# A change to a kernel

A Trainium2 kernel in raw Bass. Each change is traced through the code before it is run; then its result is given, and at the end why.

## The inputs

From the reference program:

~~~python
D_MODEL = 1024
BATCH = 1
SEQ = 1024
DEPTH = 1
CTX_LEN = 256
GRID_W = 64
N_MOD = 6
EPS = 1e-6
GLA_HEADS = 4
GLA_DK = 64
GLA_DV = 128
GLA_LR = 16
GLA_TAU = 16.0
GLA_CHUNK = 64
ML_HEADS = 4
ML_DH = 128
ML_CHUNK = 64
CONV_K = 3
N_GROUPS = 4
EXP_PER_GROUP = 8
N_EXPERTS = N_GROUPS * EXP_PER_GROUP
TOP_K = 2
D_EXPERT = 512
MOE_BLOCK = 128
GLA_QK_W = GLA_HEADS * GLA_DK
GLA_V_W = GLA_HEADS * GLA_DV
ML_W = ML_HEADS * ML_DH
MIX_W = GLA_V_W + ML_W
IN_SPLITS = (GLA_QK_W, GLA_QK_W, GLA_V_W, GLA_V_W, 2 * GLA_LR, 2 * ML_W, ML_W, ML_W, 2 * ML_HEADS, 2 * ML_HEADS)
IN_W = sum(IN_SPLITS)
D_MIX = 1024
HG_HEADS = 4
HG_KDIM = 128
HG_VDIM = 128
HG_WIDTH = HG_HEADS * HG_VDIM
HG_CHUNK = 64
SW_HEADS = 4
SW_HDIM = 64
SW_WIDTH = SW_HEADS * SW_HDIM
SW_PATTERNS = ((128, 1), (512, 4), (2048, 16))
SW_BLOCK = 128
RK_HEADS = 4
RK_HDIM = 64
RK_WIDTH = RK_HEADS * RK_HDIM
RK_DECAY_LORA = 64
RK_AAA_LORA = 64
RK_MV_LORA = 32
RK_GATE_LORA = 128
RK_GN_EPS = 64e-5
D_FF = 2816
def setup_inputs(seed=0):
    out = dict(first_inputs(seed))
    for name, value in second_inputs(seed + 1).items():
        if name != "x":
            out[name + "_2"] = value
    return out
def setup_inputs(seed=0):
    import zlib
    import numpy as np
    out = dict(_drawn_inputs(seed))
    spreads = {}
    factors = {'ml_conv_b': 8.0,
     'ml_i_b': 32.304,
     'ml_norm_g': 3.135,
     'router_group_b': 3.39,
     'router_expert_b': 4.132,
     'norm_mix_g_2': 3.732,
     'norm_ffn_g_2': 14.378,
     'norm_ple_g_2': 200.0,
     'final_norm_g_2': 22.097,
     'hgrn_gnorm_g_2': 25.276,
     'rwkv_w2_2': 8.0,
     'rwkv_a0_2': 4.74,
     'rwkv_a2_2': 4.954,
     'rwkv_k_k_2': 17.669,
     'rwkv_k_a_2': 3.34,
     'rwkv_ln_w_2': 200.0,
     'rwkv_ln_b_2': 200.0,
     'ffn_conv_b_2': 14.155,
     'ple_gate_2': 22.36,
     'p_2': 8.0,
     'ple_proj_2': 8.0}
    for name, (base, spread) in spreads.items():
        noise = np.random.default_rng([zlib.crc32(name.encode()), seed]).standard_normal(out[name].shape)
        drawn = base * np.exp(spread * noise) if base else spread * noise
        out[name] = jnp.asarray(drawn.astype(out[name].dtype))
    for name, factor in factors.items():
        out[name] = (out[name] * factor).astype(out[name].dtype)
    return out
~~~

## The kernel

This version passes the check below. Parts that the changes do not touch are left out, as marked.

~~~python
from contextlib import ExitStack, contextmanager
from dataclasses import dataclass
import math
import numpy as np
import concourse.bass as bass
from concourse import mybir
F32 = mybir.dt.float32
I32 = mybir.dt.int32
F32R = mybir.dt.float32r
ALU = mybir.AluOpType
ACT = mybir.ActivationFunctionType
AX = mybir.AxisListType
P = 128
# ... lines 14 to 25 left out
NE, EPG, NG, DE = 32, 8, 4, 512
BR = 64
NBLK = 2 * T // BR + NE
NFF = 2816
def constants():
# ... lines 31 to 61 left out
    mult = one((dist >= 0) & (dist <= 128)) + one((dist >= 0) & (dist % 4 == 0) & (dist <= 512)) \
# ... lines 63 to 73 left out
    at, const = pack(parts)
    return at, const, pack(wide)[1]
class Count:
    def __init__(self, eng, sem, base=0, n=0):
        self.eng, self.sem, self.base, self.n = eng, sem, base, n
# ... lines 79 to 88 left out
        self.const_at, self.const_dram, self.wide_dram = const_at, const, wide
        self.scratch = {}
        self.nsem = 0
    def sb(self, name, shape, dt=F32, stack=None, fill=True, packed=0):
        on = stack or self.stack
        tensor = on.enter_context(self.nc.sbuf_tensor(name, shape, dt))
        odd = -(math.prod(shape[1:]) + packed) % 64
        if odd and fill:
            on.enter_context(self.nc.sbuf_tensor(name + "_fill", [shape[0], odd], dt))
        return tensor
# ... lines 99 to 107 left out
    def sem(self, name):
        self.held.append(self.nc.alloc_semaphore(name))
        return self.held[-1]
# ... lines 111 to 130 left out
    def __init__(self, K, st, g, NR, homes=None):
        self.K, self.g, self.NR, self.NW = K, g, NR, 512
# ... lines 133 to 183 left out
    K.const = K.sb("const", [P, K.const_dram.shape[1]], fill=False)
    K.vec_tiles = -(-sum(n for _, n in VECS) // P)
    K.cols = K.sb("cols", [P, K.vec_tiles * P])
    K.modcols = K.sb("modcols", [P, 64])
    K.col_at, at = {}, 0
    for name, n in VECS:
        K.col_at[name] = at
        at += n
def stage_enter(K):
# ... lines 193 to 199 left out
    with K.stage() as st:
# ... lines 201 to 208 left out
        s_front, s_rows, s_cond, s_tc, s_zero, s_sil, s_vec = (K.sem(f"enter_{x}") for x in ("const", "rows", "cond", "cond_turned", "zero", "silu", "vec_turned"))
# ... lines 210 to 221 left out
        with nc.Block() as block:
            @block.sync
            def _(sp):
                sp.dma_start(crow[0:8, :], flat_rows(A["c"], P)).then_inc(s_cond, 16)
                sp.dma_start(crow[8:16, :], flat_rows(A["c_ctx"], P)).then_inc(s_cond, 16)
                sp.dma_start(K.const[:, front:], K.const_dram[:, front:]).then_inc(s_front, 16)
# ... lines 228 to 341 left out
def half_norm(K, st, name, src, dst, gain, h, pm, ring=None, rstd=None):
# ... lines 343 to 374 left out
def stage_norm(K, name, src, dst, ntok, gain, shift=None, scale=None, requests=None):
# ... lines 376 to 463 left out
def stage_gemm_f(K, name, groups, src, ntok, whole=None, residual=None, gcol=None, ctx=None, beside=None, first=None, following=None):
    npair = sum(g[1] for g in groups) // (2 * P)
    NT = ntok // BANK
    with K.stage() as st:
        U = range(2)
# ... lines 469 to 476 left out
        s_w, s_wh, s_wl, s_o, s_mm, s_ev = ([K.sem(f"{name}_{x}{u}") for u in U] for x in ("w", "wh", "wl", "o", "mm", "ev"))
# ... lines 478 to 573 left out
def stage_gemm_t(K, name, groups, toks, bufs=2, ready=None, outs=None):
# ... lines 575 to 581 left out
        s_o = [K.sem(f"{name}_o{i}") for i in range(NB)]
# ... lines 583 to 637 left out
def stage_project(K, tiles):
    nc, A = K.nc, K.A
    rows_dram, gate_dram = K.dram("ml_rows", [2, 2, 4, TALL]), K.dram("ml_gates", [2, 2, 4, TALL])
    NT, NH = len(tiles), T // BANK
# ... lines 642 to 644 left out
    with K.stage() as st:
        U = range(2)
        sb = lambda n, shape: K.sb(f"in1_{n}", shape, stack=st, fill=False)
# ... lines 648 to 658 left out
        s_w, s_wh, s_wl, s_o, s_mm, s_ev = ([K.sem(f"in1_{x}{u}") for u in U] for x in ("w", "wh", "wl", "o", "mm", "ev"))
        s_zero, s_smm, s_sev, s_rest = (K.sem(f"in1_small_{x}") for x in ("zero", "mm", "evicted", "const_rest"))
        s_up, s_gst, s_gin, s_lg, s_lb, s_la, s_lf, s_lst, s_cc, s_sum = (K.sem(f"in1_{x}") for x in ("up", "gates_stored", "gates_in", "logits", "biased", "log1p", "logdecay", "decay_stored", "columns_copied", "decay_sums"))
        s_ga, s_gv, s_gv0, s_end, s_chain, s_mp, s_mcol, s_ex, s_col, s_rows = (
            K.sem(f"in1_g_{x}") for x in ("act", "vec", "cleared", "ends", "chain", "mprev", "mprev_col", "exp", "cols", "rows_stored"))
# ... lines 664 to 676 left out
        with nc.Block() as block:
            @block.gpsimd
            def _(pool):
# ... lines 680 to 689 left out
                pool.dma_start(K.const[:, 0:front], K.const_dram[:, 0:front]).then_inc(s_rest, 16)
# ... lines 691 to 700 left out
                def decays(ns):
                    for n in ns:
                        pool.wait_ge(s_lf, n + 1)
# ... lines 704 to 722 left out
            def _(pe):
# ... lines 724 to 753 left out
                def sums():
                    pe.wait_ge(s_rest, 16)
                    pe.wait_ge(s_lf, NCH)
# ... lines 757 to 788 left out
            def _(dve):
# ... lines 790 to 800 left out
                def log_decay(n):
                    dve.wait_ge(s_la, 3 * n + 3)
                    dve.scalar_tensor_tensor(la[:, n, :], la[:, n, :], 0.0, le[n % 2], ALU.min, ALU.subtract).then_inc(s_lf, 1)
# ... lines 804 to 886 left out
            def _(act):
# ... lines 888 to 902 left out
                def log1p(n):
                    act.wait_ge(s_lb, n + 1)
                    if n >= 2:
                        act.wait_ge(s_lf, n - 1)
# ... lines 907 to 945 left out
def stage_values(K, name, groups, gkT, toks):
# ... lines 947 to 949 left out
    R, W, NB, NR, NC, NK = 16, 64, 4, 3, D // P, 4
# ... lines 951 to 954 left out
    with K.stage() as st:
        U = range(2)
        sb = lambda n, shape: K.sb(f"{name}_{n}", shape, stack=st)
# ... lines 958 to 964 left out
        s_w, s_o = [K.sem(f"{name}_w{i}") for i in range(NR)], [K.sem(f"{name}_o{i}") for i in range(NB)]
        s_in, s_cs = ([K.sem(f"{name}_{n}{u}") for u in U] for n in ("conv_in", "conv_stored"))
        s_z, s_wh, s_wl, s_mm, s_ev, s_tap, s_ctx, s_act, s_t, s_tc, s_ts, s_gk = (K.sem(f"{name}_{n}") for n in (
            "zero", "wh", "wl", "mm", "ev", "taps", "ctx_taps", "silu", "turned", "rows", "rows_stored", "gkeys"))
        stored = [0] * NB
        with nc.Block() as block:
            @block.gpsimd
            def _(pool):
                for u in U:
                    pool.memset(img[u][:], 0.0).then_inc(s_z, 1)
                    pool.memset(row[u][:], 0.0).then_inc(s_z, 1)
            @block.sync
            def _(sp):
# ... lines 978 to 985 left out
                def image(j):
                    u, c = j % 2, slice(tile(j) * P, tile(j) * P + P)
                    if j < 2:
                        sp.wait_ge(s_z, 4)
# ... lines 990 to 1129 left out
def stage_gla(K):
# ... lines 1131 to 1145 left out
    with K.stage() as st:
# ... lines 1147 to 1152 left out
        att = sbn("att", [P, 4, P])
# ... lines 1154 to 1156 left out
        pa = [K.ps(f"gla_att{d}", [P, 4, P], st) for d in D2]
# ... lines 1158 to 1161 left out
        s_init, s_ecol, s_dec, s_exp, s_qa, s_kake, s_qs, s_att, s_m, s_o, s_su, s_S, s_first, s_second = (K.sem(f"gla_{x}") for x in (
# ... lines 1163 to 1168 left out
        with nc.Block() as block:
            @block.sync
            def _(sp):
                for k in range(NU):
                    b, at = k % NB, scan(k) * P
                    if k >= NB:
                        sp.wait_ge(s_su, k - NB + 1)
# ... lines 1176 to 1191 left out
            def _(pool):
                for u in D2:
                    pool.memset(qa[u][:], 0.0).then_inc(s_init, 1)
                for k in range(NU):
# ... lines 1196 to 1198 left out
                    if k >= 2:
                        pool.wait_ge(s_su, k - 1)
# ... lines 1201 to 1206 left out
            def _(pe):
# ... lines 1208 to 1216 left out
                def scores(k):
# ... lines 1218 to 1220 left out
                    if nx(k) > 2:
                        pe.wait_ge(s_m, nx(k) - 2)
# ... lines 1223 to 1227 left out
                for k, (j, d) in enumerate(units):
# ... lines 1229 to 1235 left out
                    if k:
                        pe.wait_ge(s_S, k)
# ... lines 1238 to 1240 left out
                    mm.then_inc(s_su, 1)
                    if isx(k):
                        pe.wait_ge(s_m, nx(k))
# ... lines 1244 to 1247 left out
                        for h in range(4):
                            pe.matmul(po[u][:, h, :], v[b][:, h, :], att[u][:, h, :], start=True, stop=False)
# ... lines 1250 to 1292 left out
            def _(dve):
                for d in D2:
                    dve.memset(S[d][0][:], 0.0).then_inc(s_init, 1)
                    dve.memset(att[d][:], 0.0).then_inc(s_init, 1)
                    m = K.c(f"tri{d}").unsqueeze(1).to_broadcast([P, 4, P])
                    dve.tensor_copy(mask[d][:], m).then_inc(s_init, 1)
                dve.wait_ge(s_init, 8)
# ... lines 1300 to 1310 left out
                def masked(k):
# ... lines 1312 to 1315 left out
                    dve.copy_predicated(att[u][:], mask[d][:], pa[u][:]).then_inc(s_m, 1)
# ... lines 1317 to 1322 left out
                for k, (j, d) in enumerate(units):
# ... lines 1324 to 1327 left out
                    dve.wait_ge(s_su, k + 1)
                    if j >= 1 and isx(k - 2):
                        dve.wait_ge(s_o, nx(k - 2))
                    if j >= 1:
                        dve.wait_ge(s_S, k - 1)
# ... lines 1333 to 1335 left out
                    ins.then_inc(s_S, 1)
# ... lines 1337 to 1347 left out
def stage_mlstm(K):
# ... lines 1349 to 1351 left out
    NB, NU_, NCX, AHEAD = 2, 4, NCTX // P, 3
# ... lines 1353 to 1361 left out
    with K.stage() as st:
# ... lines 1363 to 1383 left out
        s_init, s_mask, s_kw, s_qk, s_dx, s_qw, s_pr, s_su, s_S, s_nd, s_den, s_o, s_sum, s_ft = (K.sem(f"ml_{x}") for x in (
            "init", "masked", "kw", "qk", "exp", "qw", "probs", "su", "S", "num_den", "den", "o", "sum", "oF_turned"))
# ... lines 1386 to 1394 left out
        with nc.Block() as block:
            @block.sync
            def _(sp):
# ... lines 1398 to 1406 left out
                def decays_in(k):
                    b, d = k % NB, units[k][1]
                    if k >= NB:
                        sp.wait_ge(s_S, k - NB + 1)
# ... lines 1411 to 1413 left out
                def masks(k):
# ... lines 1415 to 1420 left out
                for k in range(NU):
# ... lines 1422 to 1424 left out
                    if k + 2 < NU and isx(k + 2):
                        masks(k + 2)
            @block.gpsimd
            def _(pool):
                for d in D2:
                    pool.memset(S[d][0][:], 0.0).then_inc(s_init, 1)
                pool.memset(va[:, :, :, P:VW], 1.0).then_inc(s_init, 1)
# ... lines 1432 to 1436 left out
                for k, (j, d) in enumerate(units):
                    b = k % NB
                    pool.wait_ge(*here(k))
                    if k >= 2:
                        pool.wait_ge(s_su, k - 1)
# ... lines 1442 to 1453 left out
            def _(pe):
# ... lines 1455 to 1462 left out
                pe.wait_ge(s_init, 3)
                for k, (j, d) in enumerate(units):
# ... lines 1465 to 1468 left out
                    pe.wait_ge(s_init, 3)
                    pe.wait_ge(s_kw, k + 1)
                    if k:
                        pe.wait_ge(s_S, k)
                    for h in range(4):
                        mm = pe.matmul(head(psu, h), kw[d][:, h, :], va[:, c, h, :], start=True, stop=True)
                    mm.then_inc(s_su, 1)
# ... lines 1476 to 1522 left out
            def _(dve):
# ... lines 1524 to 1534 left out
                dve.wait_ge(s_init, 3)
                for k, (j, d) in enumerate(units):
# ... lines 1537 to 1546 left out
                    dve.wait_ge(s_su, k + 1)
                    if k:
                        dve.wait_ge(s_S, k)
# ... lines 1550 to 1553 left out
                    ins.then_inc(s_S, 1)
# ... lines 1555 to 1561 left out
def stage_out(K, name, w, x, tiles, gcol=None, part=None):
    NR, NF, NV, NG, AHEAD = 3, 3, 4, 3, 2
# ... lines 1564 to 1569 left out
    with K.stage() as st:
        U = range(2)
        wt = [K.sb(f"{name}_w{u}", [P, KT, P], stack=st)[:] for u in U]
        wh, wl = ([K.sb(f"{name}_{n}{u}", [P, KT, P], stack=st) for u in range(NF)] for n in ("wh", "wl"))
# ... lines 1574 to 1578 left out
        before = lambda n: [m for m in range(n) if slot(m) == slot(n)]
        pm = [K.ps(f"{name}_ps{u}", [P, 2, BANK], st) for u in range(NF)]
# ... lines 1581 to 1585 left out
        s_w, s_v, s_g, s_o = ([K.sem(f"{name}_{n}{u}") for u in range(m)] for n, m in (("w", 3), ("value_in", NV), ("gate_in", NG), ("mm", NF)))
        s_ev = [K.sem(f"{name}_ev{u}") for u in range(NF)]
# ... lines 1588 to 1594 left out
        steps = lambda i: sum({"ready": 0, "join": 1, "group": 2}[t.kind] for t in tiles[:i])
        with K.nc.Block() as block:
# ... lines 1597 to 1673 left out
            def _(pe):
# ... lines 1675 to 1693 left out
                def product(n, i, first, last):
                    k = tiles[i].k
                    for h in U:
                        t = slice(h * BANK, (h + 1) * BANK)
                        mm = matmul3(pe, pm[n % NF][:, h, :], (wh[n % NF][:, k, :], wl[n % NF][:, k, :]), (x[0][:, k, t], x[1][:, k, t]),
                                     start=first, stop=last)
                    if last:
                        mm.then_inc(s_o[n % NF], 1)
# ... lines 1702 to 1705 left out
                for i in range(N):
# ... lines 1707 to 1709 left out
                    for n in range(NF):
# ... lines 1711 to 1713 left out
                for n in range(NF, N):
                    pe.wait_ge(s_wl, n + 1)
                    pe.wait_ge(s_ev[n % NF], n // NF)
# ... lines 1717 to 1723 left out
            def _(dve):
                def weights(n):
                    dve.wait_ge(s_w[slot(n)], 16 * (len(before(n)) + 1))
                    if n >= NF:
                        dve.wait_ge(s_o[n % NF], n // NF)
                    split(dve, wt[slot(n)], wh[n % NF][:], wl[n % NF][:], s_wh, n + 1).then_inc(s_wl, 1)
                def added(n):
                    dve.wait_ge(s_o[n % NF], n // NF + 1)
                    r = K.hF[:, n, :]
                    if gcol is None:
                        dve.tensor_tensor(r, whole(pm[n % NF]), r, ALU.add).then_inc(s_ev[n % NF], 1)
                    else:
                        dve.scalar_tensor_tensor(r, whole(pm[n % NF]), gcol[:, n:n + 1], r, ALU.mult, ALU.add).then_inc(s_ev[n % NF], 1)
# ... lines 1737 to 1759 left out
                for n in range(NF):
# ... lines 1761 to 1768 left out
                for n in range(N):
                    if n + NF < N:
                        weights(n + NF)
# ... lines 1772 to 1789 left out
    K.mixstack = K.stack.enter_context(ExitStack())
    K.csil = K.sb("cond_silu", [P, 8, 2], stack=K.mixstack, fill=False)
    K.mlcol = K.sb("ml_cols", [P, 3, 2, NCH, 4], stack=K.mixstack, fill=False)
    K.ecol = K.sb("gla_decay_cols", [P, 2 * NCH, 2, 2], stack=K.mixstack, fill=False)
    K.gains = K.sb("n1_gains", [P, 2, KT], stack=K.mixstack, packed=16 + 24 * NCH + 8 * NCH)
# ... lines 1795 to 1803 left out
        K.x, K.ctx = pair("hN", T), pair("ctxN", NCTX)
# ... lines 1805 to 1819 left out
    K.mixF = K.sb("mixF", [P, KT, T], stack=K.mixstack)
# ... lines 1821 to 1828 left out
def stage_route(K):
    nc, A = K.nc, K.A
    xrows = K.dram("moe_x", [T, D])
    NT, NU = T // P, 2 * T // P
    NL = NG + NE
    NS, FAR = NBLK + 2, 65536.0
    with K.stage() as st:
        sb = lambda n, shape, dt=F32: K.sb(f"route_{n}", shape, dt, stack=st)
        rw, rb, lg = K.route_w, K.route_b, sb("logits", [P, NT, NL])
        lgt = sb("logits_t", [NL, 2, BANK])
        NR = 4
# ... lines 1840 to 1848 left out
        ends, seat = sb("ends", [NE, NS]), sb("seat", [NE, NE])
# ... lines 1850 to 1852 left out
        low, high = sb("low", [P, NU, P]), sb("high", [P, NU, NS])
        owner = sb("owner", [P, NS])
        far, wrap, yf, side = sb("far", [P, NS]), sb("wrap", [P, NS]), sb("slot", [P, NS]), sb("side", [P, 1])
# ... lines 1856 to 1858 left out
        pl = pm[:, 0:NT * NL].rearrange("p (t n) -> p t n", n=NL)
        pc, pv = pm[:, NT * NL:NT * NL + NE], pm[:, NT * NL + NE:NT * NL + NE + NS]
        pr = K.ps("route_rank", [P, NU, NE], st)
        ppos, pbase, ptab, pown = pl2[0][:, 0:NE], pl2[1][:, 0:NE], pt[0][:, 0, 0:2 * NE], pt[1][:, 0, 0:NS]
# ... lines 1863 to 1865 left out
        s_lt, s_lc, s_lg, s_t, s_tc, s_step, s_ex, s_oh, s_rank, s_tot, s_hot, s_slot = (
            K.sem(f"route_{x}") for x in ("logits_t", "logits_copied", "logits", "turned", "copied", "step", "exp", "onehot", "rank",
# ... lines 1868 to 1871 left out
        tok = lambda h: slice(64 * h, 64 * h + NL)
        with nc.Block() as block:
# ... lines 1874 to 1895 left out
            def _(pe):
# ... lines 1897 to 1906 left out
                for i in range(NT):
                    h = i // 4
                    mm = pe.transpose(pl[:, i, :], lgt[:, h, (i % 4) * P:(i % 4 + 1) * P], K.c("ident")[0:NL, 0:NL])
# ... lines 1910 to 1951 left out
            def _(dve):
# ... lines 1953 to 1980 left out
                def bounds():
# ... lines 1982 to 1986 left out
                    step(dve.tensor_scalar(ends[:], iota[e, 0:NS], endc, None, ALU.is_ge))
# ... lines 1988 to 1994 left out
                step(dve.tensor_tensor(lg[:], pl, rb[:].unsqueeze(1).to_broadcast([P, NT, NL]), ALU.add))
                gl, el = lg[:, :, 0:NG], lg[:, :, NG:NL]
# ... lines 1997 to 2041 left out
                step(dve.tensor_tensor(high[:], iota[:, 0:NS].unsqueeze(1).to_broadcast([P, NU, NS]), bc(hi, NS), ALU.is_equal))
                step(dve.tensor_tensor(high[:], high[:], bc(K.c("assigned"), NS), ALU.mult))
# ... lines 2044 to 2087 left out
        U = range(2)
        sb = lambda n, shape, dt=F32: K.sb(f"exp_{n}", shape, dt, stack=st)
# ... lines 2090 to 2095 left out
        pt, pu, ph, py = (K.ps(f"exp_{n}", [P, *shape], st) for n, shape in (
            ("turn", [KT // 2, P]), ("up", [2, FH]), ("turn_h", [KE // 2, P]), ("down", [BANK])))
# ... lines 2098 to 2280 left out
def stage_combine(K, x, gcol, g1, g2):
    nc = K.nc
    yb = K.scratch["moe_y"]
    NT, NB, NQ = T // P, 3, 4
    QT = T // NQ
    with K.stage() as st:
        U = range(2)
        sb = lambda n, shape: K.sb(f"comb_{n}", shape, stack=st)
# ... lines 2289 to 2295 left out
        s_m, s_w, s_t, s_h, s_gn, s_sq, s_st, s_ln, s_rt, s_x, s_hi, s_lo = (K.sem(f"comb_{n}") for n in (
            "second", "sum", "turned", "added", "gains", "squares", "means", "log", "root", "normed", "hi", "lo"))
        s_first = K.sem("comb_next_w")
        cols = lambda t, q: t[:, :, q * QT:(q + 1) * QT]
        with nc.Block() as block:
# ... lines 2301 to 2311 left out
            def _(act):
                def weighted(i):
                    act.wait_ge(s_g[1][i % NB], 16 * (i // NB + 1))
                    act.activation(a[1][i % NB][:], a[1][i % NB][:], ACT.Copy, scale=K.moe_w[:, 1, i:i + 1]).then_inc(s_m, 1)
# ... lines 2316 to 2347 left out
            def _(dve):
                def summed(i):
                    u = i % NB
                    dve.wait_ge(s_g[0][u], 16 * (i // NB + 1))
                    dve.wait_ge(s_m, i + 1)
# ... lines 2353 to 2423 left out
    K.moe_w = K.sb("moe_w", [P, 2, T // P], stack=plan)
    K.moe_xi, K.moe_yi = (K.sb(f"moe_{x}_rows", [P, NBLK + 2], I32, stack=plan) for x in "xy")
    K.blk_at, K.blk_of = K.sb("blk_at", [P, NE + 1], I32, stack=plan), K.sb("blk_of", [P, NBLK + 2], I32, stack=plan)
    K.blk_seen = K.sb("blk_seen", [P, NBLK + 2], I32, stack=plan)
    K.blk_slot, K.expert_of = K.sb("blk_slot", [P, NBLK + 2], I32, stack=plan), K.sb("expert_of", [P, NE], I32, stack=plan)
    with ExitStack() as weights:
        K.exp_down = K.sb("exp_w_raw_down", [P, 2 * (NCHUNK - KT), 2 * DE], stack=weights)
        K.exp_up = K.sb("exp_w_raw_up", [P, KT, 2 * DE], stack=weights)
        K.exp_raw = [K.exp_up[:, c, :] for c in range(KT)] + [K.exp_down[:, c, :] for c in range(NCHUNK - KT)]
        K.hN = K.sb("hN2", [P, KT, T], stack=weights)
        K.exp_rows = K.sb("exp_rows", [P, D // 2], stack=weights)
        K.s_rows = K.nc.alloc_semaphore("exp_rows_in")
        with ExitStack() as norm:
            K.route_w, K.route_b = K.sb("route_w", [P, KT, NG + NE], stack=norm), K.sb("route_b", [P, NG + NE], stack=norm)
            def requests(sp, s_in):
                for n, w, b in ((slice(0, NG), "router_group_w", "router_group_b"), (slice(NG, NG + NE), "router_expert_w", "router_expert_b")):
                    sp.dma_start(K.route_w[:, :, n], K.A[w][0].rearrange("(k p) n -> p k n", p=P)).then_inc(s_in, 16)
                    sp.dma_start(K.route_b[:, n], K.A[b][0].partition_broadcast(P)).then_inc(s_in, 16)
                for c in range(NEARLY):
                    request_expert(K, sp, K.exp_raw[c], c % NCHUNK, c // NCHUNK, s_in)
                sp.wait_ge(s_in, 16 * (4 + NEARLY))
            stage_norm(K, "n2", K.hF, K.hN, T, g("norm2_g"), shift=mc[:, 24:32], scale=mc[:, 32:40], requests=requests)
            stage_route(K)
        stage_experts(K)
    x = tuple(K.sb(f"hN3_{n}", [P, KT, T], stack=K.mixer_norm) for n in ("hi", "lo"))
    K.root1 = K.sb("root1", [P, T], stack=K.mixer_norm)
    K.in2_raw = [K.sb(f"in2_w{u}", [P, KT, P], stack=K.mixer_norm) for u in range(2)]
    stage_combine(K, x, mc[:, 40:48], g("final_norm_g"), g("norm_mix_g_2"))
    return x
HQ, HF_, HI, HG, BQ, BK, BV, CIN = 0, 512, 1024, 1536, 2048, 2304, 2560, 2816
LEVELS = (1, 2, 4, 8, 16, 32, 64)
def stage_hgrn(K):
    nc = K.nc
# ... lines 2457 to 2463 stand in the diff
        U = range(2)
        sb = lambda n, shape: K.sb(f"hg_{n}", shape, stack=st)
        two = lambda n, shape: [sb(f"{n}{u}", shape) for u in U]
        x, q, vt = two("f_raw", [P, T]), two("q", [P, T]), two("iT", [P, NC, P])
# ... lines 2468 to 2483 stand in the diff
            def _(sp):
                for h in range(H):
                    w, rows = h % 2, slice(h * P, (h + 1) * P)
                    if h >= 2:
                        sp.wait_ge(s_b, h - 1)
                    sp.dma_start(x[w][:], fF[rows, :]).then_inc(s_x[w], 16)
                    if h >= 2:
                        sp.wait_ge(s_o, NC * (h - 1))
                    sp.dma_start(q[w][:], qF[rows, :]).then_inc(s_qv[w], 16)
                    sp.dma_start(vt[w][:], vT[:, rows].rearrange("(c t) v -> t c v", t=P)).then_inc(s_qv[w], 16)
            @block.gpsimd
            def _(pool):
                pool.memset(reset[:], 1.0).then_inc(s_z, 1)
                pool.wait_ge(s_z, 1)
                pool.memset(chunks(reset[:])[:, :, 0:1], 0.0).then_inc(s_z, 1)
                for h in range(H):
                    for n in U:
                        pool.wait_ge(s_oc, 2 * h + n + 1)
                        pool.dma_start(out[h * P:(h + 1) * P, n * BANK:(n + 1) * BANK], od[n][:]).then_inc(s_st[n], 16)
# ... lines 2503 to 2505 left out
            def _(act):
                act.preload_act_table_set("natural_log_exp_and_others")
                def log1p(h):
                    act.wait_ge(s_x[h % 2], 16 * (h // 2 + 1))
                    if h:
                        act.wait_ge(s_lf, h)
                    step = Count(act, s_ls, 0, 3 * h)
# ... lines 2513 to 2515 left out
                def level(h, n):
                    act.wait_ge(s_d, 2 * (NL * h + n + 1))
                    act.activation(lev[h % 2][:, n, :], lev[h % 2][:, n, :], ACT.Exp).then_inc(s_e, 1)
                def keys_turned(h, n):
                    act.wait_ge(s_kt, 2 * h + n + 1)
                    if h >= 2:
                        act.wait_ge(s_su, nS(NC * (h - 1)))
                    act.activation(keT[h % 2][:, n * HALF:(n + 1) * HALF, :], pt[:], ACT.Copy).then_inc(s_ktc, 1)
                def prelude(h, s):
                    if s == 1:
                        act.wait_ge(s_nlk, h + 1)
                        if h >= 2:
                            act.wait_ge(s_lv, NC * (h - 1))
                        act.activation(k[h % 2][:], nlk[:], ACT.Exp, scale=-1.0).then_inc(s_k, 1)
                        act.wait_ge(s_b, h + 1)
                        if h >= 2:
                            act.wait_ge(s_S, nS(NC * (h - 1)))
                        act.activation(eb[h % 2][:], b[:], ACT.Exp).then_inc(s_eb, 1)
                        level(h, 0)
                        level(h, 1)
                    elif 2 <= s < NL:
                        level(h, s)
                        if s == 2:
                            act.wait_ge(s_kd, h + 1)
                            act.activation(ke[:], ke[:], ACT.Exp).then_inc(s_ke, 1)
                        if s in (4, 5):
                            keys_turned(h, s - 4)
                def copied(h, n):
# ... lines 2544 to 2546 left out
                    act.activation(od[n][:], po[n][:].rearrange("p c t -> p (c t)"), ACT.Copy).then_inc(s_oc, 1)
                log1p(0)
                for s in range(NC):
                    prelude(0, s)
                log1p(1)
                for h in range(H):
                    for c in range(NC):
# ... lines 2554 to 2559 left out
                        if c == 6 and h + 2 < H:
                            log1p(h + 2)
                copied(H - 1, 1)
            @block.vector
            def _(dve):
                def diffs(h, n):
                    L = LEVELS[n]
                    bs, ns, d = span(b[:], L), span(nb[:], L), span(lev[h % 2][:, n, :], L)
                    ref = bs[:, :, 0, L - 1:L].to_broadcast([P, T // (2 * L), L])
                    dve.tensor_tensor(d[:, :, 0, :], ref, ns[:, :, 0, :], ALU.add).then_inc(s_d, 1)
                    dve.tensor_tensor(d[:, :, 1, :], bs[:, :, 1, :], ref, ALU.subtract).then_inc(s_d, 1)
                def scaled(h, n):
                    L = LEVELS[n]
                    d = span(lev[h % 2][:, n, :], L)
                    dve.wait_ge(s_e, NL * h + n + 1)
                    dve.tensor_tensor(d[:, :, 1, :], d[:, :, 1, :], span(q[h % 2][:], L)[:, :, 1, :], ALU.mult).then_inc(s_qm, 1)
                def prelude(h, s):
                    w = h % 2
                    if s == 0:
                        dve.wait_ge(s_ls, 3 * h + 3)
                        if h:
                            dve.wait_ge(s_k, h)
                        dve.scalar_tensor_tensor(nlk[:], x[w][:], 0.0, le[:], ALU.max, ALU.add).then_inc(s_nlk, 1)
                        dve.scalar_tensor_tensor(x[w][:], x[w][:], 0.0, le[:], ALU.min, ALU.subtract).then_inc(s_lf, 1)
                        if h:
                            dve.wait_ge(s_eb, h)
                        dve.wait_ge(s_lf, h + 1)
                        dve.tensor_tensor_scan(b[:], reset[:], x[w][:], 0.0, ALU.mult, ALU.add).then_inc(s_b, 1)
                    elif s == 1:
                        dve.wait_ge(s_b, h + 1)
                        dve.scalar_tensor_tensor(nb[:], nlk[:], -1.0, b[:], ALU.mult, ALU.subtract).then_inc(s_nb, 1)
                        if h >= 2:
                            dve.wait_ge(s_lv, NC * (h - 1))
                        dve.wait_ge(s_nb, h + 1)
                        diffs(h, 0)
                        diffs(h, 1)
                    elif s == 2:
                        diffs(h, 2)
                        if h:
                            dve.wait_ge(s_kt, 2 * h)
                        last = chunks(b[:])[:, :, P - 1:P].to_broadcast([P, NC, P])
                        dve.tensor_tensor(chunks(ke[:]), last, chunks(nb[:]), ALU.add).then_inc(s_kd, 1)
                    elif s < NL:
                        diffs(h, s)
                        if s == 3:
                            dve.wait_ge(s_qv[w], 32 * (h // 2 + 1))
                            scaled(h, 0)
                        scaled(h, s - 2)
                        if s == 5:
                            dve.wait_ge(s_eb, h + 1)
                            if h >= 2:
                                dve.wait_ge(s_o, NC * (h - 1))
                            dve.tensor_tensor(qb[w][:], q[w][:], eb[w][:], ALU.mult).then_inc(s_qb, 1)
# ... lines 2613 to 2627 stand in the diff
                            if u:
                                dve.wait_ge(s_o, u)
                            dve.tensor_copy(S[0][:], psu[:]).then_inc(s_S, 1)
                        else:
                            dve.wait_ge(s_S, nS(u))
                            dve.scalar_tensor_tensor(S[c % 2][:], S[(c - 1) % 2][:], eb[h % 2][:, c * P + P - 1:c * P + P], psu[:],
                                                     ALU.mult, ALU.add).then_inc(s_S, 1)
                    if h + 1 < H:
                        prelude(h + 1, c)
            @block.tensor
            def _(pe):
                def turn(h, n):
                    pe.wait_ge(s_ke, h + 1)
                    if h or n:
                        pe.wait_ge(s_ktc, 2 * h + n)
                    for c in range(HALF):
                        mm = pe.transpose(pt[:, c, :], ke[:, (n * HALF + c) * P:(n * HALF + c + 1) * P], K.c("ident"))
                    mm.then_inc(s_kt, 1)
                def scores(u):
                    h, c = u // NC, u % NC
                    w, t = h % 2, slice(c * P, (c + 1) * P)
                    if c == 0:
                        pe.wait_ge(s_k, h + 1)
# ... lines 2651 to 2660 stand in the diff
                        pe.wait_ge(s_ktc, 2 * h + 2)
                    if u:
                        pe.wait_ge(s_S, nS(u))
                    pe.matmul(psu[:], keT[h % 2][:, c, :], vt[h % 2][:, c, :], start=True, stop=True).then_inc(s_su, 1)
                def output(u):
                    h, c = u // NC, u % NC
                    o = po[c // HALF][:, c % HALF, :]
                    if c % HALF == 0 and h:
                        pe.wait_ge(s_oc, 2 * (h - 1) + c // HALF + 1)
                    pe.wait_ge(s_m, u + 1)
                    for n in range(NS):
                        mm = pe.matmul(o, vt[h % 2][:, c, :], att[u % 2][:, n, :], start=n == 0, stop=n == NS - 1 and c == 0)
                    if c:
                        pe.wait_ge(s_S, nS(u))
                        pe.wait_ge(s_qb, h + 1)
                        mm = pe.matmul(o, S[(c - 1) % 2][:], qb[h % 2][:, c * P:(c + 1) * P], start=False, stop=True)
                    mm.then_inc(s_o, 1)
                turn(0, 0)
                turn(0, 1)
# ... lines 2680 to 2690 left out
def stage_windows(K):
# ... lines 2692 to 2694 left out
    NT = T // P
# ... lines 2696 to 2698 left out
    with K.stage() as st:
        U = range(2)
# ... lines 2701 to 2710 left out
        s_zero, s_qk, s_mask, s_v, s_s, s_m, s_x, s_pt, s_pc, s_o, s_r, s_n, s_ft, s_st = (K.sem(f"win_{n}") for n in (
            "q_zero", "qk", "mask", "v", "scores", "masked", "exp", "turned", "copied", "o", "inv", "scaled", "oF_turned", "stored"))
        s_fc = [K.sem(f"win_oF_copied{a}") for a in U]
        flat = lambda t: t[:].rearrange("p a t -> p (a t)")
        with nc.Block() as block:
# ... lines 2716 to 2729 left out
            def _(pe):
                def scores(u):
                    h, n = units[u]
                    a, W = h // 2, (n + 1) * P
                    if u >= 2:
                        pe.wait_ge(s_m, u - 1)
# ... lines 2736 to 2770 left out
            def _(dve):
# ... lines 2772 to 2782 left out
                for u, (h, n) in enumerate(units):
# ... lines 2784 to 2787 left out
                    dve.tensor_tensor_reduce(sc[u % 2][:, 0:W], flat(ps[u % 2])[:, 0:W], wide[:, T - W:T], -SC, 3e38, ALU.add, ALU.min,
                                             accum_out=mx[u % 2][:]).then_inc(s_m, 1)
# ... lines 2790 to 2796 left out
            def _(act):
# ... lines 2798 to 2804 left out
                for u, (h, n) in enumerate(units):
                    s = sc[u % 2][:, 0:(n + 1) * P]
                    act.wait_ge(s_m, u + 1)
# ... lines 2808 to 2816 left out
def stage_rwkv_prep(K):
# ... lines 2818 to 2820 left out
    DECAY = -float(np.exp(-0.5))
    with K.stage() as st:
        sb = lambda n, shape: K.sb(f"rp_{n}", shape, stack=st)
# ... lines 2824 to 2826 left out
        d = [sb(f"diff{n}", [P, T]) for n in range(2)]
# ... lines 2828 to 2831 left out
        pw, pa, pg, pn = (K.ps(f"rp_{n}", [P, 2, BANK], st) for n in ("w", "a", "g", "sum"))
        s_z, s_w, s_zc, s_in, s_mix, s_low, s_z3, s_sig, s_gc, s_vec, s_kk, s_sq, s_n, s_max, s_rt, s_e, s_bp, s_used, s_out = (
            K.sem(f"rp_{n}") for n in ("zero", "weights", "zero_column", "in", "mixed", "ranks", "products", "sigmoid", "gate_copied", "vec", "kk",
                                       "squares", "norm2", "norm2_max", "root", "exp", "bonus_sum", "raw_used", "out"))
# ... lines 2836 to 2838 left out
        NV = 13
        with nc.Block() as block:
            @block.gpsimd
            def _(pool):
                pool.memset(w2[:], 0.0).then_inc(s_z, 1)
                pool.memset(a2[:], 0.0).then_inc(s_z, 1)
                pool.memset(reset[:], 1.0).then_inc(s_z, 1)
                pool.memset(emid[:, NC:NC + 1], 1.0).then_inc(s_z, 1)
                pool.wait_ge(s_z, 4)
                pool.memset(chunks(reset[:])[:, :, 0:1], 0.0).then_inc(s_z, 1)
# ... lines 2849 to 2861 left out
            def _(dve):
# ... lines 2863 to 2872 left out
                for i in range(2):
# ... lines 2874 to 2884 left out
                    dve.wait_ge(s_z, 5)
# ... lines 2886 to 2897 left out
                    dve.wait_ge(s_e, 4 * i + 4)
# ... lines 2899 to 2912 left out
            def _(act):
# ... lines 2914 to 2917 left out
                for i in range(2):
# ... lines 2919 to 2921 left out
                    act.activation(a[:], flat(pa[:]), ACT.Sigmoid, bias=K.col("rwkv_a0_2", i)).then_inc(s_sig, 1)
# ... lines 2923 to 2930 left out
                    act.activation(ea[:], ea[:], ACT.Exp, scale=DECAY).then_inc(s_e, 1)
                    act.activation(ep[:], bm[:], ACT.Exp, scale=DECAY).then_inc(s_e, 1)
                    act.activation(en[:], bm[:], ACT.Exp, scale=-DECAY).then_inc(s_e, 1)
                    act.activation(emid[:, 0:NC], chunks(b[:])[:, :, MID], ACT.Exp, scale=DECAY).then_inc(s_e, 1)
            @block.tensor
            def _(pe):
                pe.wait_ge(s_low, 2)
                pe.wait_ge(s_w, 3 * 16)
                for i in range(2):
# ... lines 2940 to 2942 left out
                    for h in range(2):
                        t = slice(h * BANK, (h + 1) * BANK)
                        pe.matmul(pw[:, h, :], w2[:, i * P:(i + 1) * P], ranks[:, t], start=True, stop=True)
                        pe.matmul(pa[:, h, :], a2[:, i * P:(i + 1) * P], ranks[:, t], start=True, stop=True)
# ... lines 2947 to 2959 left out
def stage_rwkv(K):
    nc = K.nc
    f, y = K.rk, K.rk_y
    HD, NT, NL = 64, T // P, 5
    LV = (2, 4, 8, 16, 32)
    with K.stage() as st:
        sb = lambda n, shape: K.sb(f"rks_{n}", shape, stack=st)
        U = range(3)
# ... lines 2968 to 2971 left out
        Ms, Ns, rho = (sb(n, [P, 2, 2, HD]) for n in ("M", "N", "rho"))
# ... lines 2973 to 2977 left out
        s_d, s_fab, s_a, s_ab, s_fk, s_kk, s_t, s_tc, s_xt, s_xi, s_w, s_m, s_xx, s_x, s_kv, s_ra, s_sx, s_sxc, s_mn, s_ms, s_up, s_S, s_z, s_yz, s_y = (
# ... lines 2979 to 2983 left out
        o_lt = K.const_at["lt_c"][0]
        strict = K.const[:, o_lt:o_lt + 2 * HD]
# ... lines 2986 to 2995 left out
        with nc.Block() as block:
            @block.tensor
            def _(pe):
# ... lines 2999 to 3024 left out
                def level_w(i, n):
                    if n == 0:
                        pe.wait_ge(s_xi, i + 1)
                    else:
                        pe.wait_ge(s_x, NL * i + n)
# ... lines 3030 to 3033 left out
                def level_x(i, n):
                    pe.wait_ge(s_m, NL * i + n + 1)
                    for h in range(4):
                        for c in half:
                            mm = pe.matmul(pXX[c, 1, h, :], W[c, h, :], XX[i % 3][c, 1, h, :], start=True, stop=True)
                        if n < NL - 1:
# ... lines 3040 to 3042 left out
                def values(j):
                    pe.wait_ge(s_tc, 4 * j + 4)
                    pe.wait_ge(s_S, 2 * j + 1)
# ... lines 3046 to 3049 left out
                def solved(j):
                    pe.wait_ge(s_x, NL * j + NL)
# ... lines 3052 to 3079 left out
                def update(j, c):
                    pe.wait_ge(s_S, 1 + 2 * j + c)
# ... lines 3082 to 3087 left out
                def carried(j, c):
# ... lines 3089 to 3091 left out
                    if c:
                        mm.then_inc(s_z, 1)
                for i in range(-1, NT + 1):
                    level, j, k = 0 <= i < NT, i - 1 if i > 0 else None, i + 1 if i + 1 < NT else None
                    for n in range(NL):
# ... lines 3097 to 3122 left out
            def _(act):
                for i in range(-1, NT + 1):
# ... lines 3125 to 3135 left out
                    if i > 0:
                        act.wait_ge(s_z, i)
                        act.activation(tiles(y, i - 1), pZ[:], ACT.Copy).then_inc(s_yz, 1)
            @block.vector
            def _(dve):
# ... lines 3141 to 3155 left out
                def mask(i, n):
                    dve.wait_ge(s_w, NL * i + n + 1)
                    dve.tensor_tensor(W[:], pW[:], const4(f"cpairT{LV[n]}", 4), ALU.mult).then_inc(s_m, 1)
                def add(i, n):
                    x, p = (t[:, 1] if n == NL - 1 else t[:].rearrange("p x h t -> p (x h) t") for t in (XX[i % 3], pXX))
                    dve.wait_ge(s_xx, NL * i + n + 1)
# ... lines 3162 to 3167 left out
                def state(j, c):
                    dve.wait_ge(s_up, 2 * j + c + 1)
                    dve.tensor_tensor(S[1 - c][:], pU[:, c], Ns[:, c], ALU.add).then_inc(s_S, 1)
# ... lines 3171 to 3173 left out
                dve.memset(S[0][:], 0.0).then_inc(s_S, 1)
                for a in range(2):
                    dve.tensor_tensor(diagG[:, :, a, :], const4("cident", 2 * NT), K.rkG[:, a, :].unsqueeze(2).to_broadcast([P, 2 * NT, HD]), ALU.mult) \
                        .then_inc(s_d, 1)
                dve.wait_ge(s_d, 2)
                for i in range(-1, NT + 1):
                    level, j, k = 0 <= i < NT, i - 1 if i > 0 else None, i + 1 if i + 1 < NT else None
                    for n in range(NL):
# ... lines 3182 to 3220 left out
        K.rk_bonus, K.rk_gate, K.rk_y = (K.sb(f"rk_{n}", [P, 2, T], stack=mixed) for n in ("bonus", "gate", "y"))
# ... lines 3222 to 3230 left out
def stage_ffn_half(K, x, actT, halo, h, gain, own=None):
# ... lines 3232 to 3234 left out
    with K.stage() as st:
        U = G = range(2)
# ... lines 3237 to 3242 left out
        s_z, s_vec, s_silu = ([K.sem(f"up{h}_{n}{u}") for u in U] for n in ("z", "vec", "silu"))
# ... lines 3244 to 3247 left out
        NV = 9
# ... lines 3249 to 3258 left out
        with K.nc.Block() as block:
# ... lines 3260 to 3272 left out
            def _(pe):
                def products(i, u, g):
                    if g == 0:
                        pe.wait_ge(s_z[u], i * 4)
# ... lines 3277 to 3310 left out
                def down_products(u, i, first, last):
                    pe.wait_ge(s_wl[u], i + (NJ + 1))
                    pe.wait_ge(s_al[u], i + 1)
                    for m in (4, 5, 6, 7, 0, 1, 2, 3):
                        if first and m < 4:
                            pe.wait_ge(s_z[m // 2], (NJ // 2 - 1) * 4 + 2 * (m % 2) + 2)
# ... lines 3317 to 3331 left out
            def _(act):
                def tile(i, u):
# ... lines 3334 to 3336 left out
                    for g in G:
                        act.activation(z[u][g][:, 0:2], kept(i, u, g), ACT.Copy).then_inc(s_z[u], 1)
                        act.wait_ge(s_mm[g], i * 2 + (u + 1))
                        act.activation(z[u][g][:, 2:], pm[u][g], ACT.Copy).then_inc(s_z[u], 1)
# ... lines 3341 to 3371 left out
            def _(dve):
# ... lines 3373 to 3375 left out
                def convolved(i, u, g):
                    j = i * 2 + u
                    o = c[u][g][:]
                    dve.wait_ge(s_z[u], i * 4 + (2 * g + 2))
# ... lines 3380 to 3432 left out
def stage_embed(K, x):
    nc, A = K.nc, K.A
    NP, NT, NR, NO, NH = 2, T // P, 3, 4, T // BANK
# ... lines 3436 to 3440 left out
    with K.stage() as st:
        U = range(2)
# ... lines 3443 to 3454 left out
        s_ot, s_oc, s_o = K.sem("out_turned"), K.sem("out_copied"), [K.sem(f"out_stored{i}") for i in range(NO)]
# ... lines 3456 to 3459 left out
        with nc.Block() as block:
            @block.sync
            def _(sp):
# ... lines 3463 to 3469 left out
                for q in range(NH * UH):
                    _, a, r = unit(q)
                    sp.wait_ge(s_oc, q + 1)
# ... lines 3473 to 3476 left out
            def _(pe):
# ... lines 3478 to 3491 left out
                def turn(q):
# ... lines 3493 to 3496 left out
                    else:
                        pe.wait_ge(s_oc, q - NR + 1)
# ... lines 3499 to 3529 left out
            def _(act):
# ... lines 3531 to 3540 left out
                def turned(q):
# ... lines 3542 to 3544 left out
                    act.activation(ob[q % NO][:], pt[(PQ + q) % NR][:], ACT.Copy).then_inc(s_oc, 1)
# ... lines 3546 to 3633 left out
def program(nc, A, const_at, const, wide, out):
    with ExitStack() as stack:
        K = Core(nc, A, const_at, const, wide, out, stack)
        K.hF = K.sb("hF", [P, KT, T])
# ... lines 3638 to 3641 left out
def kernel(**inputs):
# ... lines 3643 to 3645 left out
    at, const, wide = constants()
# ... lines 3647 to 3653 left out
    for name, a in (("masks", const), ("window_masks", wide)):
# ... lines 3655 to 3659 left out
~~~

## The check

Each version is built for the chip and then run in the instruction-level simulator with its race detector on. The run must end, and the outputs must be finite and agree with the reference within bounds. A version can fail by a data race, a semaphore race, a deadlock, NaN or inf, wrong values, a read of memory that it has not written, or a refusal by the build. The simulator fills memory that was never written with NaN and refuses most reads of bytes that still belong to an earlier tile.

## Change 1, to the kernel above

~~~diff
--- before.py
+++ after.py
@@ -2457,7 +2457,8 @@
     qF, fF, vT = (K.scratch[n] for n in ("hq", "hf", "viT"))
     out = K.dram("hgrn_o", [512, T])
     H, NC, NL = 4, T // P, len(LEVELS)
-    NS = NL + 1
+    NF = sum(1 for L in LEVELS if 2 * L < 32)
+    JOINT, OWN, NS = NF, NF + 1, NF + 2
     NU = H * NC
     HALF = NC // 2
     with K.stage() as st:
@@ -2468,16 +2469,17 @@
         le, nlk, b, nb, ke, reset = (sb(n, [P, T]) for n in ("log1p", "neg_logk", "b", "logk_b", "ke", "reset"))
         lev, k, eb, qb, keT = two("levels", [P, NL, T]), two("k", [P, T]), two("e_cum", [P, T]), two("qb", [P, T]), two("keT", [P, NC, P])
         att, S, od = two("att", [P, NS, P]), two("S", [P, P]), two("o", [P, BANK])
+        keep = sb("masks", [P, NS, P])
         pa = [K.ps(f"hg_att{u}", [P, NS, P], st) for u in U]
         po = [K.ps(f"hg_o{u}", [P, HALF, P], st) for u in U]
         pt, psu = K.ps("hg_turn", [P, HALF, P], st), K.ps("hg_su", [P, P], st)
         s_x, s_qv, s_st = ([K.sem(f"hg_{n}{u}") for u in U] for n in ("x_in", "qv_in", "stored"))
-        s_z, s_ls, s_nlk, s_lf, s_b, s_nb, s_d, s_kd, s_qm, s_qb, s_k, s_e, s_eb, s_ke, s_kt, s_ktc, s_lv, s_m, s_su, s_S, s_o, s_oc = (
-            K.sem(f"hg_{n}") for n in ("zero", "log1p", "neg_logk", "logf", "b", "logk_b", "diff", "ke_log", "q_scaled", "qb", "k", "exp", "e_cum",
+        s_init, s_pz, s_z, s_ls, s_nlk, s_lf, s_b, s_nb, s_d, s_kd, s_qm, s_qb, s_k, s_e, s_eb, s_ke, s_kt, s_ktc, s_lv, s_m, s_su, s_S, s_o, s_oc = (
+            K.sem(f"hg_{n}") for n in ("masks", "joint_zero", "zero", "log1p", "neg_logk", "logf", "b", "logk_b", "diff", "ke_log", "q_scaled", "qb", "k", "exp", "e_cum",
                                        "ke", "turned", "keT", "scores", "masked", "update", "S", "o", "o_copied"))
         span = lambda t, L: t.rearrange("p (n h l) -> p n h l", h=2, l=L)
         chunks = lambda t: t.rearrange("p (c t) -> p c t", t=P)
-        masks = K.const[:, K.const_at["pair1"][0]:K.const_at["pair1"][0] + NS * P].rearrange("p (l t) -> p l t", l=NS)
+        masks = K.const[:, K.const_at["pair1"][0]:K.const_at["pair1"][0] + (NL + 1) * P].rearrange("p (l t) -> p l t", l=NL + 1)
         nS = lambda u: u // NC * (NC - 1) + u % NC
         with nc.Block() as block:
             @block.sync
@@ -2613,15 +2615,24 @@
                     else:
                         scaled(h, s - 2)
                         scaled(h, s - 1)
+                for u in U:
+                    dve.memset(pa[u][:, JOINT, :], 0.0).then_inc(s_pz, 1)
+                dve.tensor_copy(keep[:, 0:NF, :], masks[:, 0:NF, :]).then_inc(s_init, 1)
+                dve.tensor_copy(keep[:, OWN, :], masks[:, NL, :]).then_inc(s_init, 1)
+                dve.tensor_tensor(keep[:, JOINT, :], masks[:, NF, :], masks[:, NF + 1, :], ALU.add).then_inc(s_init, 1)
+                for n in range(NF + 2, NL):
+                    dve.wait_ge(s_init, n - NF + 1)
+                    dve.tensor_tensor(keep[:, JOINT, :], keep[:, JOINT, :], masks[:, n, :], ALU.add).then_inc(s_init, 1)
                 dve.wait_ge(s_z, 2)
                 for s in range(NC):
                     prelude(0, s)
+                dve.wait_ge(s_init, 3 + NL - NF - 2)
                 for u in range(NU):
                     h, c = u // NC, u % NC
                     dve.wait_ge(s_lv, u + 1)
                     if u >= 2:
                         dve.wait_ge(s_o, u - 1)
-                    dve.tensor_tensor(att[u % 2][:], pa[u % 2][:], masks, ALU.mult).then_inc(s_m, 1)
+                    dve.tensor_tensor(att[u % 2][:], pa[u % 2][:], keep[:], ALU.mult).then_inc(s_m, 1)
                     if c < NC - 1:
                         dve.wait_ge(s_su, nS(u) + 1)
                         if c == 0:
@@ -2651,10 +2662,17 @@
                         pe.wait_ge(s_qm, NL * (h + 1))
                     if u >= 2:
                         pe.wait_ge(s_m, u - 1)
-                    for n in range(NL):
+                    for n in range(NF):
                         o = lev[w][:, n, t]
                         pe.matmul(pa[u % 2][:, n, :], o, o, start=True, stop=True)
-                    pe.matmul(pa[u % 2][:, NL, :], k[w][:, t], q[w][:, t], start=True, stop=True).then_inc(s_lv, 1)
+                    if u < 2:
+                        pe.wait_ge(s_pz, u + 1)
+                    for n in range(NF, NL):
+                        L, o = LEVELS[n], lev[w][:, n, t]
+                        M = max(L, 32)
+                        for j in range(0, P, 2 * L):
+                            pe.matmul(pa[u % 2][j:j + M, JOINT, j + L:j + 2 * L], o[:, j:j + M], o[:, j + L:j + 2 * L], start=True, stop=True)
+                    pe.matmul(pa[u % 2][:, OWN, :], k[w][:, t], q[w][:, t], start=True, stop=True).then_inc(s_lv, 1)
                 def update(u):
                     h, c = u // NC, u % NC
                     if c == 0:
~~~

### Trace

1. Hunks in order.
 - Hunk 1: `NS = NL + 1` (8) becomes `NF`, `JOINT, OWN, NS = NF, NF + 1, NF + 2`.
 - Hunk 2: new SBUF tile `keep`; `att` and `pa` change shape through `NS`; new semaphores `s_init`, `s_pz`; the `masks` view is now sized by `NL + 1`.
 - Hunk 3 (vector): two memsets of `pa[u][:, JOINT, :]`, a build of `keep`, a wait on `s_init`, and the mask product reads `keep`.
 - Hunk 4 (tensor): `scores` runs levels 0..NF-1 whole, then partial blocks into slot JOINT, then OWN.

2. Constants. LEVELS is 1,2,4,8,16,32,64. The test `2 * L < 32` holds for 1,2,4,8 (16 < 32) and fails at L=16, since 32 < 32 is false. So NF=4, JOINT=4, OWN=5, NS=6, NL=7. The `masks` view keeps 8 slots of 128 columns from `pair1`, the same bytes as before. The unpacking has 24 names on the left, and the strings gain "masks" and "joint_zero" at the front, also 24, in matching order.

3. SBUF. `keep` adds 6·128·4 = 3072 bytes per partition; `att` drops 2·2·512 = 2048. Growth is 1024 bytes. The stage's total cannot be formed, since the size of `K.const` and the other residents are left out. Could the name clash of tile "hg_masks" and semaphore "hg_masks" matter? The PSUM tiles and the SBUF tiles from `two("o", ...)` are already passed the same name, `hg_o0/1`, to `K.ps` and `K.sb`, but those are not semaphores. Nothing printed shows one table for tensors and semaphores together.

4. PSUM layout. `pa[u]` goes from 4096 to 3072 bytes, one and a half banks. Does `pa[1]` then start in the middle of a bank that holds JOINT and OWN of `pa[0]`? If it did, the tensor engine's slots 0 and 1 of `pa[1]` would meet the vector engine's read of `pa[0]` slots 4 and 5 in one bank, which the Trainium skill's PSUM page makes a collision. The body of `K.ps` is left out. The expert stage gives evidence: "turn_h" is `[KE // 2, P]`, and with DE=512 a KE of 4 makes it 1 KiB, followed by "down" of `[BANK]`. An unpadded layout would tend to push that bank-sized tile over a boundary. That suggests whole-bank slots, though KE and FH are not printed. With padding the sum is 2+2+1+1+1+1 = 8 banks, as before, and inside `pa[u]` slots 0-3 fill the first bank while 4 and 5 lie in the second. This place stays slightly open.

5. Partial blocks, by hand.
 - L=16, M=32, j=0,32,64,96: rows j..j+31, columns j+16..j+31.
 - L=32, M=32, j=0,64: rows 0-31 × columns 32-63, and rows 64-95 × columns 96-127.
 - L=64, M=64, j=0: rows 0-63 × columns 64-127.

 Operand shapes: `o[:, j:j+M]` is [128,M], `o[:, j+L:j+2*L]` is [128,L], and the output is [M,L]. They agree. Output start partitions are 0, 32, 64 and 96, with 32 rows at 96. The Trainium skill's TensorE page names 0/32/64/96 as column tile positions, and shows 4×4 packing measured, so 96 is legal. Both operands start at partition 0 with all 128 rows, so no two row tiles differ.

6. Do the blocks overwrite each other? In rows 0-31 the columns are 16-31 (L=16), 32-63 (L=32), 64-127 (L=64): disjoint. Rows 32-63 have 48-63 and 64-127. Rows 64-95 have 80-95 and 96-127. Rows 96-127 have 112-127 only. No overlap, so order between them does not matter.

7. Does `start=True` harm earlier blocks in the bank? The PSUM page says it clears bits over the bank and quadrants, not data, and writes only the addressed elements. Every matmul here has `start=True, stop=True`, so nothing needs accumulation; the cleared bits are harmless, and the zeros from the memset stay where no block lands.

8. Values. Are the needed pairs all inside the blocks? `output` uses `att` as rhs with `vt` as lhsT, so rows are sources and columns are targets. `diffs` puts key factors in half 0 and `scaled` multiplies q into half 1, so a valid pair is row in the first half, column in the second: rows j..j+L-1, columns j+L..j+2L-1. The blocks cover exactly that, with 16 surplus rows at L=16. Those surplus elements are rows j+16..j+31 against the same columns, query factor times query factor, finite as in the old full product. `keep` is zero there unless one of masks 16, 32, 64 covers them; within one 32-block a second-half × second-half pair belongs to none. The mask definitions are left out, but the old code needed this selection from a symmetric product. The three masks are disjoint, so the sum is 0 or 1.

9. `keep` build. Slots 0-3 come from masks 0-3, OWN from mask 7 (`NL`), the mask formerly used with k·q, and JOINT from 4+5. `range(NF + 2, NL)` is just n=6: wait `s_init` ≥ 6-4+1 = 3, add mask 6, reaching 4. The final wait is 3+7-4-2 = 4. It precedes the first read, and all six slots are written. The read-after-write on the vector engine has its semaphore, as the VectorE page demands. `K.const` is loaded in stage_enter, with its front part in stage_project, stages well before this one.

10. Zeroing order. The vector engine memsets `pa[0]` then `pa[1]`, raising `s_pz` to 1, then 2. The tensor engine waits `s_pz` ≥ 1 at u=0 and ≥ 2 at u=1, before slot JOINT. The queue is strict FIFO, so 1 means `pa[0]`. Could the level matmuls n=0..3, issued before that wait, collide with the memset? They write the first bank of the tile, and the memset the second, under padding. Memset on PSUM is fp32 by VectorE, legal. For u=2 and u=15, `pe.wait_ge(s_m, u - 1)` follows the earlier read of that buffer; blocks repeat at the same positions, so the zeros elsewhere remain for ever.

11. Read side. `s_lv` sits on the OWN matmul, the last in program order; matmuls complete in order, so all 11 before it (4 plus 4+2+1) have landed. `dve.wait_ge(s_lv, u + 1)` precedes the product, which has one PSUM input and one SBUF input of [128,6,128]. Counts of `s_lv` and `s_m` stay one per unit, so waits such as `s_lv ≥ NC*(h-1)` hold.

12. `output` runs n=0..5, starting at 0 and stopping at 5 when c is 0, otherwise on the state product. The sum over six slots equals the former sum over eight. No deadlock: the memsets precede every vector wait, so `s_pz` always reaches 2.

13. Weighing. No certain fault is found. The riskiest new access is the partial write into JOINT with stale zeros around it, closed by the bits-only clear of `start=True` and by `pe.wait_ge(s_pz, u + 1)`. The remaining risk is the 1.5-bank `pa` tile under the unseen `K.ps`, which would show as a bank conflict, and behind it a refusal over 1 KiB of space. The forecast is a pass.

Verdict before the run: it passes the check (chance of passing: 80 in 100).

### Result

The version passed the check. It also gave the right result on a Trainium2 chip.

## Why change 1 passed

A near version deadlocked:

~~~text
DeadlockException: Deadlock detected!
simulate(): machine quiescent with 26 timeline(s) still parked — deadlock:
  core 0 I-10595: parked on SemWait { wait: SyncWait { sync_type: semaphore, id: 113, ant_name: Some("hg_b"), wait_mode: sem_ge_imm, wait_value: Some(1), wait_reg: None }, receive_overhead_ns: 0 }
  core 0 I-10610: parked on SemWait { wait: SyncWait { sync_type: semaphore, id: 130, ant_name: Some("hg_o_copied"), wait_mode: sem_ge_imm, wait_value: Some(1), wait_reg: None }, receive_overhead_ns: 8 }
[cut]
~~~

From that version to this one:

~~~diff
--- before.py
+++ after.py
@@ -2622,5 +2622,5 @@
                 dve.tensor_tensor(keep[:, JOINT, :], masks[:, NF, :], masks[:, NF + 1, :], ALU.add).then_inc(s_init, 1)
                 for n in range(NF + 2, NL):
-                    dve.wait_ge(s_init, n + 1 - NF + 1)
+                    dve.wait_ge(s_init, n - NF + 1)
                     dve.tensor_tensor(keep[:, JOINT, :], keep[:, JOINT, :], masks[:, n, :], ALU.add).then_inc(s_init, 1)
                 dve.wait_ge(s_z, 2)
~~~

The place where the near version broke is the count on `s_init` while `keep` is built. With LEVELS of seven entries, NF is 4 and NL is 7. Three instructions raise `s_init` to 3: two `tensor_copy` and the `tensor_tensor` that adds masks 4 and 5. The loop `range(NF + 2, NL)` runs once, n=6, and `dve.wait_ge(s_init, n - NF + 1)` asks for 3, which is already owed by earlier instructions on the same queue. It also orders the read of `keep[:, JOINT, :]` after its write. The add then raises the count to 4, which `dve.wait_ge(s_init, 3 + NL - NF - 2)` needs.

The near version waits for `n + 1 - NF + 1`, which is 4. Only the add behind that wait can make 4, so the vector queue stops there, before `prelude(0, 0)`. The printed part of the message fits: `hg_b` stays below 1 because the scan that raises `s_b` is never reached, and `hg_o_copied` below 1 because no output is ever made. The line parked on `s_init` itself is likely in the cut part. The rule comes from the code: a wait may not ask for an increment that stands behind it in its own queue.

The trace in hindsight. The forecast was right, and step 9 decided it: it recounted the wait as 3 with three increments before it, and the final wait as 4. Its closing remark on `K.const` rested partly on left-out lines. Step 4 rested on a guess about the left-out `K.ps` (whole-bank slots), and steps 10 and 13 leaned on it; the check reported no bank conflict and the chip result was right too, but the lines of `K.ps` that would settle the layout are not printed. Step 3 left the space total and the shared name "hg_masks" open; the build accepted both. Step 8 relied on unseen mask definitions, and the matching values settle that. Step 13 ranked the partial write into JOINT as riskiest and did not name the `s_init` count, though step 9 had closed it.

To carry over. Where a loop of waits and increments runs on one queue over one semaphore, put the first index into the wait and count the increments that stand before it; the wait must not need its own instruction's increment.
